# A change to a kernel

A Trainium2 kernel in raw Bass. Each change is traced through the code before it is run; then its result is given, and at the end why.

## The inputs

From the reference program:

~~~python
D_MODEL = 1024
BATCH = 1
SEQ = 1024
DEPTH = 2
DEC_BATCH = 8
DEC_SEQ = 4
PAST_LEN = 8192
PAGE_SIZE = 128
N_EVEN = (DEPTH + 1) // 2
N_ODD = DEPTH // 2
H_A = 4
DK_A = 128
DV_A = 128
CONV_W = 4
CHUNK_A = 64
G_B = 4
DG_B = 128
CHUNK_B = 128
H_C = 4
DK_C = 128
DV_C = 256
CHUNK_C = 64
D_FF = 4 * D_MODEL
EPS = 1e-6
QK_A = H_A * DK_A
V_A = H_A * DV_A
CONV_CH = 2 * QK_A + V_A
W_B = G_B * DG_B
D_IN_EVEN = CONV_CH + V_A + 2 * H_A + 2 * W_B
D_MIX_EVEN = V_A + W_B
QK_C = H_C * DK_C
V_C = H_C * DV_C
D_IN_ODD = 2 * QK_C + V_C + 2 * H_C + V_C
kernel_name = 'hybrid_gdn_sgu_mlstm_step'
~~~

The reference program's inputs, by name, type and shape:

~~~text
x_prompt: float32 [1, 1024, 1024]
x_sample: float32 [8, 4, 1024]
state_gdn: float32 [1, 8, 4, 128, 128]
state_gdn_conv: float32 [1, 8, 3, 1536]
state_mlstm_c: float32 [1, 8, 4, 128, 256]
state_mlstm_n: float32 [1, 8, 4, 128]
state_mlstm_m: float32 [1, 8, 4]
norm_g: float32 [2, 4, 1024]
w_in_even: float32 [1, 1024, 3080]
conv_w: float32 [1, 4, 1536]
a_log: float32 [1, 4]
dt_bias: float32 [1, 4]
gdn_norm_g: float32 [1, 128]
sgu_norm_g: float32 [1, 4, 128]
sgu_w: float32 [1, 4, 128, 128]
sgu_b: float32 [1, 4, 128]
w_out_even: float32 [1, 1024, 1024]
w_in_odd: float32 [1, 1024, 3080]
gate_b_odd: float32 [1, 8]
mlstm_norm_g: float32 [1, 256]
w_out_odd: float32 [1, 1024, 1024]
w_ff1: float32 [2, 1024, 4096]
w_ff2: float32 [2, 4096, 1024]
~~~

## The kernel

This version passes the check below. Parts that the changes do not touch are left out, as marked.

~~~python
from contextlib import ExitStack
import concourse.bass as bass
from concourse import mybir
F32 = mybir.dt.float32
F32R = mybir.dt.float32r
ALU = mybir.AluOpType
ACT = mybir.ActivationFunctionType
P = 128
D = 1024
KT = D // P
NP = 1024
NB, LS = 8, 4
NS = NB * LS
T = NP + NS
TG = 3
N = T // TG
TILES = NP // P
H = 4
DFF = 4 * D
CONVW = 4
NCONV = 12
NCH = 24
GATE0 = 2048
DV = 256
# ... lines 25 to 27 left out
LEVELS = 7
# ... lines 29 to 31 left out
FG = 8
FK = DFF // P // FG
U_IN, U_OUT, U_FF = NCH, KT, FG * 2 * FK
U_LAYER = U_IN + U_OUT + U_FF
J_IN, J_OUT, J_W1, J_W2 = TG * NCH, TG * KT, TG * FK, TG * KT
# ... lines 37 to 42 stand in the diff
          w_in_odd, gate_b_odd, mlstm_norm_g, w_out_odd, w_ff1, w_ff2,
          y_prompt, y_sample, gdn_p, gdn_s, conv_p, conv_s, sguv_s, c_p, c_s, n_p, n_s, m_p, m_s):
    ctx = ExitStack()
    with ctx:
        sems = {}
        def S(name):
            if name not in sems:
                sems[name] = ctx.enter_context(nc.semaphore(name))
            return sems[name]
        def sb(name, shape, dt=F32):
            return ctx.enter_context(nc.sbuf_tensor(name, shape, dt))
        xT = sb("xT", [P, KT, T])
        hhi = sb("hhi", [P, KT, T], F32R)
        hlo = sb("hlo", [P, KT, T], F32R)
        wst = sb("wst", [P, 2, 1024])
        whi = sb("whi", [P, 2, 1024], F32R)
        wlo = sb("wlo", [P, 2, 1024], F32R)
        arena_at = -(-nc.sbuf_base // 32) * 32
        arena = sb("arena", [P, 2 * KT * T])
        ident = sb("ident", [P, P])
        ones = sb("ones", [P, P])
# ... lines 64 to 73 left out
        sel = sb("sel", [H, H, P])
        par = sb("par", [P, P])
# ... lines 76 to 81 left out
        small = sb("small", [P, 8, H])
# ... lines 83 to 85 left out
        epsc = sb("epsc", [P, 1])
        rows4 = sb("rows4", [H, 2, P])
# ... lines 88 to 90 left out
        def B4(i):
            return B[i][:, :].rearrange("p (h n) -> p h n", h=4)
        def carve(*shapes, at=0):
            out = []
            for shape in shapes:
                size = 1
                for s in shape:
                    size *= s
                v = arena[:, at:at + size]
                if len(shape) > 1:
                    names = "abcd"[:len(shape)]
                    v = v.rearrange("p (" + " ".join(names) + ") -> p " + " ".join(names),
                                    **dict(zip(names, shape)))
                out.append(v)
                at += size
            assert at <= 2 * KT * T, at
            return out
        acc, sq2, ssum, lnss, rstd, hf2 = carve((KT, T), (2, T), (T,), (T,), (T,), (2, T))
        half = arena_at + 4 * KT * T
        h1hi = nc.alloc_sbuf_tensor_at("h1hi", [P, FK, T], F32R, offset=half)
        h1lo = nc.alloc_sbuf_tensor_at("h1lo", [P, FK, T], F32R, offset=half + 4 * FK * T)
        x_tm, rows_in = carve((2, D), (P,))
        xc2, cy2, pout2, cs_tm = carve((2, XCW), (2, T), (2, T), (NCONV * P,))
        tail_tm = carve((NCONV * P,), at=KT * T)[0]
        gT = carve((T,), at=(KT + 3) * T)[0]
        csT, tails, cw2 = carve((NCONV, NB * 3), (NCONV, 3 + NB * 3), (2, CONVW), at=(KT + 7) * T)
# ... lines 117 to 123 stand in the diff
            (T,), (T,), (T,), (T,), (T,), (T,), (T,), (NB, LS + 1), (NB, LS + 1), (NB, LS + 1),
            (2 * NB,), (2 * NB,), (2 * NB,), (2 * NB,), (4,), at=ml_at)
# ... lines 126 to 140 stand in the diff
        def ml_map(n, k=0):
            keys = ["X2", "WTm", "E", "QD", "ST", "OF", "KW", "V1", "HN"]
            shapes = [(2, NCH, n), (H, n), (H, n), (H, n), (H, n), (8, n), (H, P), (H, DV + 1), (H, DV)]
# ... lines 144 to 149 left out
        proj = [nc.dram_tensor(f"proj{l}", (NCH, P, T), F32) for l in range(2)]
# ... lines 151 to 153 left out
        def phase_end(eng, who, wait=True):
            phases[who] = phases.get(who, 0) + 1
            eng.drain().then_inc(S("phase_end"), 1)
            if wait:
# ... lines 158 to 168 left out
        def _(sp):
            def load(u, k, src):
                sp.wait_ge(S("w_split"), u + 1)
                dst = wst[:, k % 2, :]
                if len(src.shape) == 3:
                    dst = dst.rearrange("p (a b) -> p a b", a=src.shape[1])
# ... lines 175 to 185 stand in the diff
                with sp.Fori(0, 4) as i:
                    for k in range(2):
                        load(i * 2 + (u + U_IN + k), k, cols_of(w_out[l][0], i * (2 * P) + k * P))
                with sp.Fori(0, FG) as g:
# ... lines 190 to 192 left out
                    for k in range(FK):
                        rows = w_ff2[l][bass.ds(g * (FK * P), FK * P), 2 * k * P:2 * (k + 1) * P]
                        load(g * (2 * FK) + (ug + FK + k), k, rows.rearrange("(t p) n -> p t n", p=P))
        @block.tensor
# ... lines 197 to 219 stand in the diff
                        mm(bank, whi[:, k % 2, t * P:(t + 1) * P], hhi[:, t, tok], start=t == 0, stop=False)
                        mm(bank, whi[:, k % 2, t * P:(t + 1) * P], hlo[:, t, tok], start=False, stop=False)
                    for tg in range(TG):
                        last = mm(B[(k % 2) * TG + tg][:, 0:N], wlo[:, k % 2, t * P:(t + 1) * P],
                                  hhi[:, t, tg * N:(tg + 1) * N], start=False, stop=t == KT - 1)
                        if t == KT - 1:
                            last.then_inc(S("job_done"), 1)
                pe.drain().then_inc(S("w_used"), 1)
            def linear(u0, a0, iters, split0=None):
                with pe.Fori(0, iters) as i:
                    for k in range(2):
                        unit8(i * 2 + (u0 + k), k,
                              lambda j: pe.wait_ge(S("act_evac"), i * BANKS + (a0 + j + 1)),
                              split0 if k == 0 else None)
            def load_x():
                pe.wait_ge(S("ident_ready"), 1)
                pe.wait_ge(S("rows_loaded"), 16 * 6)
                pe.transpose(B[6][:, 0:P], rows_in[:, 0:P], ident[:, :]).then_inc(S("par_T"), 1)
                with pe.Fori(0, TILES // 2) as i:
                    for k in range(2):
                        pe.wait_ge(S(f"x_loaded{k}"), i * 16 + 16)
                        for q in range(2):
                            pe.wait_ge(S("xT_copied"), i * 4 + (2 * k + q + 1))
                            for c in range(4):
                                last = pe.transpose(B[2 * k + q][:, c * P:(c + 1) * P],
                                                    x_tm[:, k, (4 * q + c) * P:(4 * q + c + 1) * P], ident[:, :])
                            last.then_inc(S("x_turned"), 1)
                pe.wait_ge(S("x_loaded0"), 16 * (TILES // 2 + 1))
                for q in range(2):
                    pe.wait_ge(S("xT_copied"), 2 * TILES + q + 1)
                    for c in range(4):
                        last = pe.transpose(B[q][:, c * NS:(c + 1) * NS],
                                            x_tm[0:NS, 0, (4 * q + c) * P:(4 * q + c + 1) * P], ident[0:NS, 0:NS])
                    last.then_inc(S("x_turned"), 1)
# ... lines 254 to 276 left out
            def ff(l):
# ... lines 278 to 280 left out
                with pe.Fori(0, FG) as g:
                    def bank1(j):
                        if j < BANKS:
                            pe.wait_ge(S("dve_evac"), g * J_W2 + (d0 + j + 1))
                        else:
# ... lines 286 to 301 stand in the diff
                pe.wait_ge(S("act_evac"), BANKS + J_IN)
                for c in range(NCONV):
                    last = pe.transpose(B[c // 4][0:27, (c % 4) * P:(c % 4 + 1) * P], tails[:, c, :], ident[:, :])
                last.then_inc(S("tails_T"), 1)
            def gdn_prep():
# ... lines 307 to 312 left out
                mm(B[7][:, 72:104], ones[0:NS, :], gtmp[0:NS, 3, 0:32]).then_inc(S("cum_done"), 1)
# ... lines 314 to 318 left out
                last.then_inc(S("gc_rows"), 1)
                pe.wait_ge(S("sgw_loaded"), 16 * (4 + NB))
                for g in range(H):
# ... lines 322 to 342 stand in the diff
                w("kn")
                for h in range(H):
                    last = mm(B4(3)[0:n, h, 0:n], QH[:, 4 + h, :], QH[:, 4 + h, :])
# ... lines 346 to 386 left out
                w("rhs")
                w("ofb")
# ... lines 389 to 394 stand in the diff
                for h in range(H):
                    mm(B4(4)[0:n, h, :], m["XiT"](h), m["RU"][0:n, h, :], start=True, stop=False)
# ... lines 397 to 414 left out
                if n == P:
                    for h in range(H):
                        last = mm(B4(6)[:, h, :], m["KD"][:, h, :], m["VN"][:, h, :])
# ... lines 418 to 424 stand in the diff
                        pe.wait_ge(S("gs_vm"), h + 1)
                        if h:
# ... lines 427 to 450 left out
            def ml(t, n, k=0, xin=None):
                m = ml_map(n, k)
                X = m["X"]
# ... lines 454 to 477 left out
                for h in range(H):
                    bank = B[(0, 1, 6, 7)[h]]
# ... lines 480 to 507 left out
                for half in range(2):
                    for h in range(H):
                        last = pe.transpose(B4(4 + half)[:, h, 0:n], m["HN"][0:n, h, half * P:(half + 1) * P],
                                            ident[0:n, 0:n])
# ... lines 512 to 517 stand in the diff
                        b = (2 * t + q) % 4
                        if 2 * t + q >= 4:
# ... lines 520 to 523 left out
                        last.then_inc(S("x_turned"), 1)
            load_x()
            for l in range(2):
# ... lines 527 to 539 left out
                gate_turn(l)
                phase_end(pe, "pe")
# ... lines 542 to 550 stand in the diff
                    phase_end(pe, "pe")
                    with pe.Fori(0, TILES // 2) as i:
# ... lines 553 to 560 left out
                phase_end(pe, "pe", wait=False)
# ... lines 562 to 567 left out
        def _(act):
            A_ = act.activation
            def hi(u, k):
                act.wait_ge(S("w_used"), u + 1)
                act.wait_ge(S(f"w_loaded{k % 2}"), 8 * u + (16 - 8 * (k % 2)))
                A_(whi[:, k % 2, :], wst[:, k % 2, :], ACT.Copy).then_inc(S("w_hi"), 1)
            def norm_sq(nn, src, ready, squared=False):
                for c in range(0 if squared else KT):
# ... lines 576 to 578 left out
                    A_(sq2[:, c % 2], src[:, c], ACT.Square).then_inc(S("squared"), 1)
                act.wait_ge(S("sumsq"), nn + 1)
                for tg in range(TG):
                    A_(lnss[:, tg * N:(tg + 1) * N], B[tg][:, 0:N], ACT.Ln, bias=epsc[:, :],
                       scale=1.0 / D).then_inc(S("lnss"), 1)
                act.wait_ge(S("lnss"), TG * (nn + 1))
                A_(rstd[:, :], lnss[:, :], ACT.Exp, scale=-0.5).then_inc(S("rstd"), 1)
            def norm_hi(m):
                for c in range(KT):
# ... lines 588 to 594 stand in the diff
                A_(par[:, :], B[6][:, 0:P], ACT.Copy).then_inc(S("par_ready"), 1)
            def plain_unit(j0, c_par, u, k, s0, func, nb):
                act.wait_ge(S("row_free"), s0)
                for tg in range(TG):
                    act.wait_ge(S("job_done"), j0 + tg + 1)
                    A_(pout2[:, k % 2, tg * N:(tg + 1) * N], B[(k % 2) * TG + tg][:, 0:N], func)\
                        .then_inc(S("act_evac"), 1)
            def in_proj(l):
# ... lines 603 to 607 left out
                def conv(i, k):
                    j = i * 6 + (j0 + k * TG)
                    act.wait_ge(S("tails_ready"), i * 2 + (k + 1))
# ... lines 611 to 664 left out
            def gdn_prep():
# ... lines 666 to 669 left out
                A_(hvec[:, 2, :], hvec[:, 0, :], ACT.Exp).then_inc(S("gexp"), 1)
# ... lines 671 to 674 left out
                A_(gtmp[:, 2, :], gtmp[:, 1, :], ACT.Exp, scale=-1.0).then_inc(S("gp"), 1)
                act.wait_ge(S("gp"), 2)
                A_(gtmp[:, 1, :], gtmp[:, 2, :], ACT.Ln, bias=1.0).then_inc(S("gp"), 1)
                act.wait_ge(S("gc_ready"), 1)
                A_(cols[:, :, 2, :], cols[:, :, 0, :], ACT.Exp).then_inc(S("gexp"), 1)
                act.wait_ge(S("gc_ready"), 2)
                A_(cols[:, :, 3, :], cols[:, :, 3, :], ACT.Exp).then_inc(S("gexp"), 1)
                A_(cols[:, 0:TILES, 4, :], B[7][:, 36:68].rearrange("p (t h) -> p t h", h=H), ACT.Exp)\
                    .then_inc(S("gexp"), 1)
                A_(keepb[:, 0:2, :].rearrange("p a b -> p (a b)"), B[7][:, 72:104], ACT.Exp)\
                    .then_inc(S("gexp"), 1)
                act.wait_ge(S("gc_rows"), 1)
# ... lines 687 to 720 stand in the diff
                s(A_(m["DT"][0:n], m["DT"][0:n], ACT.Exp), "DTe")
                w("vssr")
# ... lines 723 to 728 left out
                for h in range(H):
                    A_(m["RW"][0:n, h, :], B4(5)[0:n, h, :], ACT.Copy, scale=tcol[0:n, 2, h:h + 1])
                    A_(m["KD"][0:n, h, :], B4(5)[0:n, h, :], ACT.Copy, scale=tcol[0:n, 3, h:h + 1])
                    last = A_(m["RU"][0:n, h, :], B4(6)[0:n, h, :], ACT.Copy, scale=tcol[0:n, 1, h:h + 1])
# ... lines 733 to 748 stand in the diff
                act.wait_ge(S("z_ready"), 2)
                z = gtmp[:, 0, :]
                A_(gtmp[:, 1, :], z, ACT.Abs).then_inc(S("mp"), 1)
                act.wait_ge(S("mp"), 1)
                A_(gtmp[:, 2, :], gtmp[:, 1, :], ACT.Exp, scale=-1.0).then_inc(S("mp"), 1)
                act.wait_ge(S("mp"), 2)
                A_(gtmp[:, 1, :], gtmp[:, 2, :], ACT.Ln, bias=1.0).then_inc(S("mp"), 1)
                act.wait_ge(S("m_rows"), 1)
                for b0, dst in ((0, IR), (3, LF)):
                    for q in range(2):
                        A_(dst[0:H, q * 512:(q + 1) * 512], B[b0 + q][0:H, :], ACT.Copy)
                    A_(dst[0:H, NP:T], B[b0 + 2][0:H, 0:NS], ACT.Copy).then_inc(S("m_rows_sb"), 1)
                act.wait_ge(S("m_keep_in"), 1)
                A_(KPR[0:H, :], KPR[0:H, :], ACT.Exp).then_inc(S("m_rows_done"), 1)
# ... lines 763 to 769 left out
            def ml(t, n, k=0, xin=None):
# ... lines 771 to 784 left out
                for h in range(H):
                    act.wait_ge(S("ms_num"), h + 1) if n == NS else (w("num", t + 1) if h == 0 else None)
                    bank = B[(0, 1, 6, 7)[h]]
# ... lines 788 to 808 left out
            for l in range(2):
# ... lines 810 to 831 left out
                A_(gates[0:NS, TILES, :], B[4][0:NS, 64:72], ACT.Copy).then_inc(S("gates_sb"), 1)
                phase()
# ... lines 834 to 842 stand in the diff
                    phase()
                    with act.Fori(0, TILES // 2) as i:
# ... lines 845 to 862 left out
        def _(dve):
# ... lines 864 to 867 left out
            def add_squares(nn):
                for c in range(KT):
                    dve.wait_ge(S("squared"), KT * nn + c + 1)
                    if c == 0:
                        ins = dve.tensor_copy(ssum[:, :], sq2[:, 0])
                    else:
                        dve.wait_ge(S("squares_added"), KT * nn + c)
                        ins = dve.tensor_tensor(ssum[:, :], ssum[:, :], sq2[:, c % 2], ALU.add)
# ... lines 876 to 878 left out
            def pre_norm(nn, m):
# ... lines 880 to 883 left out
                def rest(c):
                    dve.wait_ge(S("h_hi"), KT * m + c + 1)
                    dve.tensor_tensor(hlo[:, c], hf2[:, c % 2], hhi[:, c].bitcast(F32), ALU.subtract)\
                        .then_inc(S("h_split"), 1)
                for c in range(KT):
                    if c >= 2:
                        dve.wait_ge(S("h_split"), KT * m + c - 1)
# ... lines 891 to 895 left out
            def post_norm(nn, added=False):
                if not added:
# ... lines 898 to 909 stand in the diff
                dve.sem_inc(S("tails_ready"), 2)
                dve.sem_inc(S("h1_split"), 2)
                dve.sem_inc(S("xT_copied"), 4)
                dve.memset(epsc[:, :], EPS)
                with dve.Fori(0, TILES // 2) as i:
                    for k in range(2):
                        for q in range(2):
                            dve.wait_ge(S("x_turned"), i * 4 + (2 * k + q + 1))
                            dve.tensor_copy(xT[:, 4 * q:4 * q + 4, bass.ds(i * (2 * P) + k * P, P)],
                                            B4(2 * k + q)).then_inc(S("xT_copied"), 1)
                for q in range(2):
                    dve.wait_ge(S("x_turned"), 2 * TILES + q + 1)
                    dve.tensor_copy(xT[:, 4 * q:4 * q + 4, NP:T],
                                    B[q][:, 0:4 * NS].rearrange("p (c n) -> p c n", c=4)).then_inc(S("xT_copied"), 1)
            def conv_block(i, k):
# ... lines 925 to 938 left out
                for j in range(CONVW):
# ... lines 940 to 942 left out
                    for o, x in parts:
                        if j == 0:
                            ins = dve.tensor_scalar(o, x, cw[:, 0:1], None, ALU.mult)
                        else:
                            ins = dve.scalar_tensor_tensor(o, x, cw[:, j:j + 1], o, ALU.mult, ALU.add)
                    ins.then_inc(S("tap"), 1)
# ... lines 949 to 951 left out
                dve.tensor_copy(tails[:, bass.ds(c, 1), 3:27].rearrange("p a (b s) -> p (a b) s", s=3),
                                smp[:, :, LS:LS + 3]).then_inc(S("tails_ready"), 1)
            def in_proj(l):
                u0 = U0[l]
                if l == 0:
                    dve.memset(xc2[:, :, 0:3], 0.0)
                    dve.wait_ge(S("csT_ready"), 1)
                    lo(0, 0)
                    with dve.Fori(0, 6) as i:
# ... lines 961 to 966 stand in the diff
                else:
                    with dve.Fori(0, NCH // 2) as i:
                        for k in range(2):
                            lo(i * 2 + (u0 + k + 1), (k + 1) % 2)
            def ff_group(l, g, last):
# ... lines 972 to 974 left out
                for k in range(FK):
                    lo(g * (2 * FK) + (u0 + k + 1), (k + 1) % 2)
                    for tg in range(TG):
                        j = k * TG + tg
                        dve.wait_ge(S("h1_hi"), g * J_W1 + (q0 + j + 1))
                        dve.tensor_tensor(relu2[:, j % 2], relu2[:, j % 2], relu2[:, j % 2], ALU.mult)\
                            .then_inc(S("h1_sq"), 1)
                        dve.wait_ge(S("h1_sq"), g * J_W1 + (q0 + j + 1))
# ... lines 983 to 998 left out
            TT, STT = dve.tensor_tensor, dve.scalar_tensor_tensor
# ... lines 1000 to 1028 left out
            def gdn(t, n, lv, lv0):
                m = gdn_map(n)
                X, QH = m["X"], m["QH"]
# ... lines 1032 to 1038 left out
                    last = dve.tensor_copy(m["XX"][0:n, q], bcm(ident[0:n, 0:n], [n, 4, n]))
# ... lines 1040 to 1092 left out
                if n == P:
                    s(TT(St[:, :, :], St[:, :, :], bcl(gl, [P, H, P]), ALU.mult), "sg")
                    w("sg")
                    w("ds")
                    s(TT(St[:, :, :], St[:, :, :], B4(6), ALU.add), "state")
# ... lines 1098 to 1104 stand in the diff
                if n == NS:
                    gls = keepb[:, 0:2, :].rearrange("p a (b h) -> p (a b) h", h=H)
                    for h in range(H):
# ... lines 1108 to 1167 left out
            def ml(t, n, k=0, xin=None):
                m = ml_map(n, k)
                X = m["X"]
# ... lines 1171 to 1239 left out
            for l in range(2):
# ... lines 1241 to 1247 left out
                    dve.sem_inc(S("conv_act"), 2)
# ... lines 1249 to 1260 left out
                else:
                    ml_prep()
                    phase()
                    with dve.Fori(0, TILES // 2) as i:
                        for k in range(2):
# ... lines 1266 to 1276 stand in the diff
                        dve.wait_ge(S("squared"), i * 2 + (KT * (4 * l + 1) + k + 1))
                        dve.wait_ge(S("squares_added"), i * 2 + (KT * (4 * l + 1) + k))
                        dve.tensor_tensor(ssum[:, :], ssum[:, :], sq2[:, k], ALU.add).then_inc(S("squares_added"), 1)
# ... lines 1280 to 1290 left out
        def _(pool):
            dma = pool.dma_start
# ... lines 1293 to 1296 left out
            def step(ins):
                done[0] += 1
                ins.then_inc(S("const_step"), 1)
                pool.wait_ge(S("const_step"), done[0])
# ... lines 1301 to 1338 left out
            def load_x():
                r = rows_in
                step(pool.memset(r[:, :], 0.0))
                dma(r[0:64, :], norm_g.rearrange("l q (c p) -> (l q c) p", p=P)).then_inc(S("rows_loaded"), 16)
                dma(r[64:112, :], conv_w.rearrange("e j (c p) -> (e j c) p", p=P)).then_inc(S("rows_loaded"), 16)
                dma(r[112:113, :], gdn_norm_g).then_inc(S("rows_loaded"), 16)
# ... lines 1345 to 1364 stand in the diff
                    dma(cs_tm[0:24, :], state_gdn_conv[0].rearrange("b j c -> (b j) c")).then_inc(S("wg_loaded"), 16)
                dma(wg[:, :, :], w_in[l][0, :, GATE0:GATE0 + 2 * H].rearrange("(t p) n -> p t n", p=P))\
                    .then_inc(S("wg_loaded"), 16)
                def send(i, c0, k):
                    dst = pr[bass.ds(i * 2 + (c0 + k), 1)].rearrange("a p t -> (a p) t")
                    dma(dst, pout2[:, k]).then_inc(S("stored"), 16)
                    pool.wait_ge(S("stored"), i * 32 + 16 * (l * NCH + c0 + k + 1))
                    pool.sem_inc(S("row_free"), 1)
                if l == 0:
                    with pool.Fori(0, NCONV // 2) as i:
                        for k in range(2):
                            pool.wait_ge(S("conv_act"), i * 2 + (2 + k + 1))
# ... lines 1377 to 1380 left out
                with pool.Fori(0, (NCH - first) // 2) as i:
                    for k in range(2):
                        pool.wait_ge(S("act_evac"), i * 6 + (AE0[l] + BANKS + (first + k + 1) * TG))
                        send(i, first, k)
                if l == 0:
                    pool.wait_ge(S("tails_sb"), 1)
                    dma(conv_p[0, 0], tail_tm[0:3, :]).then_inc(S("state_out"), 16)
                    dma(conv_s[0].rearrange("b j c -> (b j) c"), tail_tm[3:27, :]).then_inc(S("state_out"), 16)
                    pool.wait_ge(S("state_out"), 32)
# ... lines 1390 to 1404 stand in the diff
                src = proj[l][c0:c1, :, bass.ds(t * P, n)].rearrange("c p t -> p c t")
                dma(X[:, c0:c1], src).then_inc(S(name), 16)
            def gdn_early(t, n, X):
                tile_in(0, t, n, X, "g_xin", 0, 12)
                tile_in(0, t, n, X, "g_xin", 20, NCH)
            def gating_v(t, n):
                VB = gdn_map(n)["VB"]
                pool.wait_ge(S("g_vsr"), t + 1)
                pool.tensor_tensor(VB[0:n], VB[0:n], GSG[0:n], ALU.mult).then_inc(S("g_vb"), 1)
            def out_state(m, h):
                cs = m["CS2"][:, h % 2]
                pool.wait_ge(S("ms_upd"), (h + 1) * NB)
                dma(c_s[0, :, h].rearrange("b k v -> k b v"), cs[:, :, 0:DV]).then_inc(S(f"cs_out{h % 2}"), 16)
# ... lines 1418 to 1428 stand in the diff
                in_proj(l)
                phase()
                if l == 0:
                    gdn_prep()
                    phase()
                    X = gdn_map(P)["X"]
# ... lines 1435 to 1451 left out
                    tile_in(0, TILES, NS, m["X"], "g_xgate", 12, 20)
# ... lines 1453 to 1474 left out
                        tile_in(1, k, P, ml_map(P, k)["X"], f"m_xin{k}")
# ... lines 1476 to 1478 left out
                            tile_in(1, i * 2 + (k + 2), P, ml_map(P, k)["X"], f"m_xin{k}")
# ... lines 1480 to 1486 left out
                    tile_in(1, TILES, NS, m["X"], "m_xin0")
# ... lines 1488 to 1509 left out
            for t in range(TILES + 1):
                pool.wait_ge(S("y_copied"), 2 * t + 2)
                n = P if t < TILES else NS
                dst = y_prompt[0, t * P:(t + 1) * P, :] if t < TILES else y_sample.rearrange("b s d -> (b s) d")
# ... lines 1514 to 1538 left out
~~~

## The check

Each version is built for the chip and then run in the instruction-level simulator with its race detector on. The run must end, and the outputs must be finite and agree with the reference within bounds. A version can fail by a data race, a semaphore race, a deadlock, NaN or inf, wrong values, a read of memory that it has not written, or a refusal by the build. The simulator fills memory that was never written with NaN and refuses most reads of bytes that still belong to an earlier tile.

## Change 1, to the kernel above

~~~diff
--- before.py
+++ after.py
@@ -37,6 +37,7 @@
 J_LAYER = J_IN + J_OUT + FG * (J_W1 + J_W2)
 A_LAYER = J_IN + J_OUT + FG * J_W1
 D_LAYER = FG * J_W2
+RS = 384
 BANKS = 6
 def build(nc, x_prompt, x_sample, state_gdn, state_gdn_conv, state_mlstm_c, state_mlstm_n, state_mlstm_m,
           norm_g, w_in_even, conv_w, a_log, dt_bias, gdn_norm_g, sgu_norm_g, sgu_w, sgu_b, w_out_even,
@@ -117,7 +118,7 @@
         St, GR, WT, WTS, BROW, BROWS, GSG, gdn_end = carve(
             (H, P), (T,), (H, P), (H, NS), (H, P), (H, NB, LS), (H, P), (1,))
         gdn_at = 4 * 512 + T + 2 * H * NS
-        sgw_in = carve((H, P), at=8192)[0]
+        sgw_in = carve((H, P), at=6400)[0]
         CN, ROWM, ROWW = carve((H, DV + 1), (T,), (T,))
         ml_at = H * (DV + 1) + 2 * T + 4
         IR, LF, BR, MR, AR, LWR, RST, MSX, D0X, D1X, MPR, MLA, BLA, KPR, fixr = carve(
@@ -126,15 +127,14 @@
         relu2 = sb("relu2", [P, 2, N])
         cum = sb("cum", [P, TILES + 1, 12])
         def gdn_map(n):
-            keys = ["X", "QH", "SQ", "RB", "OF", "DT", "A", "XX", "RW", "KD", "RU", "VN", "ON", "VB"]
-            shapes = [(NCH, n), (8, n), (8, n), (8, n), (8, n), (H, n), (H, n), (2, 2 * 2, n)] + [(H, P)] * 6
+            keys = ["X", "QH", "SQ", "RB", "OF", "DT", "A", "QD", "NW", "XX", "RW", "KD", "RU", "VN", "ON", "VB"]
+            shapes = [(NCH, n), (8, n), (8, n), (8, n), (8, n)] + [(H, n)] * 4 + [(2, 2 * 2, n)] + [(H, P)] * 6
             if n == NS:
                 keys += ["SS", "NWM", "QDM", "VNM"]
                 shapes += [(NB, H, P), (H, NB, NS), (H, NB, NS), (NB, P)]
             m = dict(zip(keys, carve(*shapes, at=gdn_at)))
             m["Dm"], m["E"] = m["SQ"][:, 0:4], m["SQ"][:, 4:8]
-            m["T2"], m["NW"] = m["RB"][:, 0:4], m["RB"][:, 4:8]
-            m["QD"] = m["E"]
+            m["T2"] = m["RB"][:, 0:4]
             m["Xi"] = lambda h: m["XX"][0:n, h // 2, h % 2, :]
             m["XiT"] = lambda h: m["XX"][0:n, h // 2, 2 + h % 2, :]
             return m
@@ -175,11 +175,32 @@
                 sp.dma_start(dst, src).then_inc(S(f"w_loaded{k % 2}"), 16)
             def cols_of(w, c0):
                 return w[:, bass.ds(c0, P)].rearrange("(t p) n -> p t n", p=P)
+            for t in range(2):
+                sp.dma_start(x_tm[:, t, :], x_prompt[0, t * P:(t + 1) * P, :]).then_inc(S(f"x_loaded{t}"), 16)
+            with sp.Fori(0, TILES // 2 - 1) as i:
+                for k in range(2):
+                    sp.wait_ge(S("x_turned"), i * 4 + (2 * k + 2))
+                    sp.dma_start(x_tm[:, k, :], x_prompt[0, bass.ds(i * (2 * P) + (k + 2) * P, P), :])\
+                        .then_inc(S(f"x_loaded{k}"), 16)
+            sp.wait_ge(S("x_turned"), 2 * TILES - 2)
+            sp.dma_start(x_tm[0:NS, 0, :], x_sample.rearrange("b s d -> (b s) d")).then_inc(S("x_loaded0"), 16)
             for l in range(2):
                 u = U0[l]
                 with sp.Fori(0, 8) as i:
                     for k in range(2):
                         load(i * 2 + (u + k), k, cols_of(w_in[l][0], i * (2 * P) + k * P))
+                if l == 0:
+                    sp.wait_ge(S("conv_act"), 2 + NCONV)
+                    sp.wait_ge(S("tails_ready"), 2 + NCONV)
+                    sp.wait_ge(S("filled"), 1)
+                    one = lambda dst, src: sp.dma_start(dst, src).then_inc(S("sgw_loaded"), 16)
+                    one(sgw_in, sgu_w[0].rearrange("g p q -> p g q"))
+                    for b in range(NB):
+                        one(WTS[b * LS:(b + 1) * LS, :, b * LS:(b + 1) * LS],
+                            sgu_w[0, :, 0:LS, 0:LS].rearrange("g p q -> p g q"))
+                    one(BROW[0:1], sgu_b[0:1])
+                    one(GSG, sgu_norm_g.broadcast_to([P, H, P]))
+                    one(BROWS[0:1, :, 0:1, :], sgu_b[0:1, :, 0:LS].unsqueeze(2))
                 with sp.Fori(0, 4) as i:
                     for k in range(2):
                         load(i * 2 + (u + 16 + k), k, cols_of(w_in[l][0], i * (2 * P) + (in_cols(16) + k * P)))
@@ -197,23 +218,29 @@
         def _(pe):
             def mm(out, lhsT, rhs, start=True, stop=True):
                 return pe.matmul(out, lhsT, rhs, start=start, stop=stop)
-            def job(bank, w, tg):
+            def job(kt, bank, w, xhi, xlo, tg):
                 n = 0
-                for (a, b) in ((whi, h1hi), (whi, h1lo), (wlo, h1hi)):
-                    for t in range(FK):
+                for (a, b) in ((whi, xhi), (whi, xlo), (wlo, xhi)):
+                    for t in range(kt):
                         last = mm(B[bank][:, 0:N], w(a, t), b[:, t, tg * N:(tg + 1) * N],
-                                  start=n == 0, stop=n == 3 * FK - 1)
+                                  start=n == 0, stop=n == 3 * kt - 1)
                         n += 1
                 return last
             def w_ready(u):
                 pe.wait_ge(S("w_split"), u + 3)
             def unit8(u, k, wait_bank, split0=None):
                 w_ready(u)
+                if split0 is None:
+                    for tg in range(TG):
+                        wait_bank(k * TG + tg)
+                        last = job(KT, (k % 2) * TG + tg, lambda a, t: a[:, k % 2, t * P:(t + 1) * P], hhi, hlo, tg)
+                        last.then_inc(S("job_done"), 1)
+                    pe.drain().then_inc(S("w_used"), 1)
+                    return
                 for tg in range(TG):
                     wait_bank(k * TG + tg)
                 for t in range(KT):
-                    if split0 is not None:
-                        pe.wait_ge(S("h_split"), split0 + t + 1)
+                    pe.wait_ge(S("h_split"), split0 + t + 1)
                     for tg in range(TG):
                         bank = B[(k % 2) * TG + tg][:, 0:N]
                         tok = slice(tg * N, (tg + 1) * N)
@@ -286,16 +313,18 @@
                             pe.wait_ge(S("act_evac"), g * J_W1 + (a0 + j + 1))
                     for k in range(FK):
                         unit8(g * (2 * FK) + (u0 + k), k, bank1, KT * (2 * l + 1) if k == 0 else None)
-                    pe.wait_ge(S("h1_split"), g * J_W1 + (l * FG * J_W1 + J_W1 + 2))
                     for k in range(FK):
                         w_ready(g * (2 * FK) + (u0 + FK + k))
                         for oc in range(2):
                             for tg in range(TG):
                                 j = (2 * k + oc) * TG + tg
+                                if j < TG:
+                                    pe.wait_ge(S("h1_split"), g * J_W1 + (l * FG * J_W1 + (FK - 1) * TG + tg + 3))
                                 if j >= BANKS:
                                     pe.wait_ge(S("dve_evac"), g * J_W2 + (d0 + j + 1))
-                                job(j % BANKS, lambda a, t: a[:, k % 2, t * 2 * P + oc * P:t * 2 * P + (oc + 1) * P],
-                                    tg).then_inc(S("job_done"), 1)
+                                job(FK, j % BANKS,
+                                    lambda a, t: a[:, k % 2, t * 2 * P + oc * P:t * 2 * P + (oc + 1) * P],
+                                    h1hi, h1lo, tg).then_inc(S("job_done"), 1)
                         pe.drain().then_inc(S("w_used"), 1)
             def conv_tails():
                 pe.wait_ge(S("tails_ready"), 2 + NCONV)
@@ -322,21 +351,25 @@
                     pe.transpose(B4(3)[:, g, :], sgw_in[:, g, :], ident[:, :])
                     last = pe.transpose(B[4][0:NS, g * NS:(g + 1) * NS], WTS[0:NS, g, :], ident[0:NS, 0:NS])
                 last.then_inc(S("sgw_T"), 1)
-            def gdn(t, n, lv, lv0):
+            def gdn_front(t, n):
+                m = gdn_map(n)
+                w = lambda name: pe.wait_ge(S("g_" + name), t + 1)
+                s = lambda ins, name: ins.then_inc(S("g_" + name), 1)
+                w("sq")
+                mm(B4(0)[:, :, 0:n], ones[:, :], m["SQ"][:, 0:4, :])
+                s(mm(B4(1)[:, :, 0:n], ones[:, :], m["SQ"][:, 4:8, :]), "ss")
+                w("gr")
+                for h in range(H):
+                    last = mm(B4(2)[:, h, 0:n], sel[:, h, :], rows4[:, 0, 0:n])
+                s(last, "bc")
+                for g in range(H):
+                    last = pe.transpose(B4(7)[0:n, g, :], m["X"][:, 20 + g, :], ident[:, :])
+                s(last, "vsT")
+            def gdn(t, n, lv, lv0, more=False):
                 m = gdn_map(n)
                 X, QH, SQ, OF = m["X"], m["QH"], m["SQ"], m["OF"]
                 w = lambda name, v=None: pe.wait_ge(S("g_" + name), t + 1 if v is None else v)
                 s = lambda ins, name: ins.then_inc(S("g_" + name), 1) if name else ins
-                w("sq")
-                mm(B4(0)[:, :, 0:n], ones[:, :], SQ[:, 0:4, :])
-                s(mm(B4(1)[:, :, 0:n], ones[:, :], SQ[:, 4:8, :]), "ss")
-                for g in range(H):
-                    last = pe.transpose(B4(7)[0:n, g, :], X[:, 20 + g, :], ident[:, :])
-                s(last, "vsT")
-                w("gr")
-                for h in range(H):
-                    last = mm(B4(2)[:, h, 0:n], sel[:, h, :], rows4[:, 0, 0:n])
-                s(last, "bc")
                 for h in range(H):
                     last = pe.transpose(B4(6)[0:n, h, :], X[:, 8 + h, :], ident[:, :])
                 s(last, "vT")
@@ -389,6 +422,8 @@
                 for h in range(H):
                     last = mm(B4(3)[:, h, 0:n], m["RW"][0:n, h, :], m["XiT"](h))
                 s(last, "w")
+                if more:
+                    gdn_front(t + 1, n)
                 w("state")
                 w("nw")
                 w("qk")
@@ -418,7 +453,7 @@
                     s(last, "ds")
                 w("on")
                 for h in range(H):
-                    last = pe.transpose(B4(7)[:, h, 0:n], m["ON"][0:n, h, :], ident[0:n, 0:n])
+                    last = pe.transpose(B4(4)[:, h, 0:n], m["ON"][0:n, h, :], ident[0:n, 0:n])
                 s(last, "oT")
                 if n == NS:
                     for h in range(H):
@@ -512,6 +547,7 @@
                     s(last, ("z", "oT")[half])
             def store_y():
                 pe.wait_ge(S("x_ready"), 4 * KT)
+                pe.wait_ge(S("x_share"), 4 * KT)
                 for t in range(TILES + 1):
                     n = P if t < TILES else NS
                     for q in range(2):
@@ -542,9 +578,12 @@
                 if l == 0:
                     gdn_prep()
                     phase_end(pe, "pe")
-                    with pe.Fori(0, TILES) as t:
-                        gdn(t, P, LEVELS, lambda v: t * (2 * LEVELS) + v)
+                    gdn_front(0, P)
+                    with pe.Fori(0, TILES - 1) as t:
+                        gdn(t, P, LEVELS, lambda v: t * (2 * LEVELS) + v, more=True)
+                    gdn(TILES - 1, P, LEVELS, lambda v: (TILES - 1) * 2 * LEVELS + v)
                     phase_end(pe, "pe")
+                    gdn_front(TILES, NS)
                     gdn(TILES, NS, LEVELS_S, lambda v: TILES * 2 * LEVELS + v)
                 else:
                     ml_prep()
@@ -588,7 +627,11 @@
                     act.wait_ge(S("h_full"), KT * m + c + 1)
                     A_(hhi[:, c], hf2[:, c % 2], ACT.Copy).then_inc(S("h_hi"), 1)
             def x_ready(l_posts):
-                return lambda c: act.wait_ge(S("x_ready"), KT * (l_posts - 1) + c + 1) if l_posts else None
+                def wait(c):
+                    if l_posts:
+                        act.wait_ge(S("x_ready"), KT * (l_posts - 1) + c + 1)
+                        act.wait_ge(S("x_share"), KT * (l_posts - 1) + c + 1)
+                return wait
             def load_x():
                 act.sem_inc(S("act_evac"), BANKS)
                 act.wait_ge(S("par_T"), 1)
@@ -687,34 +730,53 @@
                 for q in range(2):
                     A_(GR[0:H, q * 512:(q + 1) * 512], B[q][0:H, :], ACT.Copy)
                 A_(GR[0:H, NP:T], B[2][0:H, 0:NS], ACT.Copy)
-            def rms_cols(s, w, ssq, lnv, out, width, n, chain):
-                w(chain)
-                s(A_(lnv, ssq, ACT.Ln, bias=epsc[0:n, :], scale=1.0 / width), chain + "l")
-                w(chain + "l")
-                s(A_(out, lnv, ACT.Exp, scale=-0.5), chain + "r")
-            def gdn(t, n):
+            def rms_cols(t, n):
+                act.wait_ge(S("g_oss"), t + 1)
+                A_(small[0:n, 4, :], small[0:n, 3, :], ACT.Ln, bias=epsc[0:n, :], scale=1.0 / P)\
+                    .then_inc(S("g_ossl"), 1)
+            def rms_exp(t, n):
+                act.wait_ge(S("g_ossl"), t + 1)
+                A_(small[0:n, 5, :], small[0:n, 4, :], ACT.Exp, scale=-0.5).then_inc(S("g_ossr"), 1)
+            def gdn_squares(t, n):
+                m = gdn_map(n)
+                A_(rows4[:, 0, 0:n], GR[0:H, bass.ds(t * P, n)], ACT.Copy).then_inc(S("g_gr"), 1)
+                act.wait_ge(S("g_xin"), (t + 1) * 32)
+                A_(m["SQ"], m["X"][:, 0:8, :], ACT.Square).then_inc(S("g_sq"), 1)
+            def gdn_rms(t, n, end=None):
+                m = gdn_map(n)
+                w = lambda name: act.wait_ge(S("g_" + name), t + 1)
+                s = lambda ins, name: ins.then_inc(S("g_" + name), 1)
+                w("vsT")
+                for g in range(H):
+                    last = A_(m["VB"][0:n, g, :], B4(7)[0:n, g, :], ACT.Square, accum_out=small[0:n, 0, g:g + 1])
+                s(last, "vss")
+                w("ss")
+                A_(m["RB"][:, 0:4], B4(0)[:, :, 0:n], ACT.Ln, bias=epsc[:, :])
+                s(A_(m["RB"][:, 4:8], B4(1)[:, :, 0:n], ACT.Ln, bias=epsc[:, :]), "ln")
+                w("vss")
+                s(A_(small[0:n, 1, :], small[0:n, 0, :], ACT.Ln, bias=epsc[0:n, :], scale=1.0 / P), "vssl")
+                if end is not None:
+                    out_squares(end, n)
+                    rms_cols(end, n)
+                w("ln")
+                s(A_(m["RB"], m["RB"], ACT.Exp, scale=-0.5), "rb")
+                if end is not None:
+                    rms_exp(end, n)
+                w("bc")
+                s(A_(m["E"], B4(2)[:, :, 0:n], ACT.Exp), "E")
+                w("vssl")
+                s(A_(small[0:n, 2, :], small[0:n, 1, :], ACT.Exp, scale=-0.5), "vssr")
+            def out_squares(t, n):
+                m = gdn_map(n)
+                act.wait_ge(S("g_o"), t + 1)
+                for h in range(H):
+                    last = A_(m["ON"][0:n, h, :], B4(5)[0:n, h, :], ACT.Square, accum_out=small[0:n, 3, h:h + 1])
+                last.then_inc(S("g_oss"), 1)
+            def gdn(t, n, more=False):
                 m = gdn_map(n)
                 X = m["X"]
                 w = lambda name, v=None: act.wait_ge(S("g_" + name), t + 1 if v is None else v)
                 s = lambda ins, name: ins.then_inc(S("g_" + name), 1) if name else ins
-                s(A_(rows4[:, 0, 0:n], GR[0:H, bass.ds(t * P, n)], ACT.Copy), "gr")
-                act.wait_ge(S("g_xin"), (t + 1) * 32)
-                s(A_(m["SQ"], X[:, 0:8, :], ACT.Square), "sq")
-                w("vsT")
-                for g in range(H):
-                    last = A_(m["VB"][0:n, g, :], B4(7)[0:n, g, :], ACT.Square, accum_out=small[0:n, 0, g:g + 1])
-                s(last, "vss")
-                w("vss")
-                s(A_(small[0:n, 1, :], small[0:n, 0, :], ACT.Ln, bias=epsc[0:n, :], scale=1.0 / P), "vssl")
-                w("ss")
-                A_(m["RB"][:, 0:4], B4(0)[:, :, 0:n], ACT.Ln, bias=epsc[:, :])
-                s(A_(m["RB"][:, 4:8], B4(1)[:, :, 0:n], ACT.Ln, bias=epsc[:, :]), "ln")
-                w("ln")
-                s(A_(m["RB"], m["RB"], ACT.Exp, scale=-0.5), "rb")
-                w("bc")
-                s(A_(m["E"], B4(2)[:, :, 0:n], ACT.Exp), "E")
-                w("vssl")
-                s(A_(small[0:n, 2, :], small[0:n, 1, :], ACT.Exp, scale=-0.5), "vssr")
                 w("du")
                 s(A_(m["Dm"][0:n], m["Dm"][0:n], ACT.Exp, scale=-1.0), "D")
                 w("dtu")
@@ -733,16 +795,20 @@
                 s(last, "rhs")
                 w("ofb")
                 s(A_(hhi[:, 4:8, bass.ds(t * P, n)], m["OF"][:, 4:8], ACT.Copy), "hib")
+                if more:
+                    w("qd")
+                    gdn_squares(t + 1, n)
                 w("w")
                 w("qn")
                 s(A_(m["NW"], B4(3)[:, :, 0:n], ACT.Copy, scale=-1.0), "nw" if n == P else "nws")
                 w("vnew")
                 s(A_(m["VN"][0:n], B4(4)[0:n], ACT.Copy), "vns")
-                w("o")
-                for h in range(H):
-                    last = A_(m["ON"][0:n, h, :], B4(5)[0:n, h, :], ACT.Square, accum_out=small[0:n, 3, h:h + 1])
-                s(last, "oss")
-                rms_cols(s, w, small[0:n, 3, :], small[0:n, 4, :], small[0:n, 5, :], P, n, "oss")
+                if more:
+                    gdn_rms(t + 1, n, end=t)
+                else:
+                    out_squares(t, n)
+                    rms_cols(t, n)
+                    rms_exp(t, n)
                 w("ofa")
                 s(A_(hhi[:, 0:4, bass.ds(t * P, n)], m["OF"][:, 0:4], ACT.Copy), "hi")
             def ml_prep():
@@ -834,9 +900,14 @@
                 if l == 0:
                     gdn_prep()
                     phase()
-                    with act.Fori(0, TILES) as t:
-                        gdn(t, P)
+                    gdn_squares(0, P)
+                    gdn_rms(0, P)
+                    with act.Fori(0, TILES - 1) as t:
+                        gdn(t, P, more=True)
+                    gdn(TILES - 1, P)
                     phase()
+                    gdn_squares(TILES, NS)
+                    gdn_rms(TILES, NS)
                     gdn(TILES, NS)
                 else:
                     ml_prep()
@@ -898,12 +969,19 @@
                     add_squares(nn)
                 l, q = nn // 4, nn % 4
                 p = nn // 2
+                def share(c):
+                    dve.wait_ge(S("mix_normed"), KT * p + c + 1)
+                    dve.tensor_tensor(xT[:, c, 0:RS], xT[:, c, 0:RS], hf2[:, c % 2, 0:RS], ALU.add)\
+                        .then_inc(S("x_share"), 1)
                 dve.wait_ge(S("rstd"), nn + 1)
                 for c in range(KT):
                     if c >= 2:
                         dve.wait_ge(S("x_ready"), KT * p + c - 1)
                     dve.scalar_tensor_tensor(hf2[:, c % 2], acc[:, c], gain(l, q, c), rstd[:, :], ALU.mult,
                                              ALU.mult).then_inc(S("mix_normed"), 1)
+                    if c:
+                        share(c - 1)
+                share(KT - 1)
             def load_x():
                 dve.sem_inc(S("dve_evac"), BANKS)
                 dve.sem_inc(S("w_split"), 2)
@@ -961,6 +1039,7 @@
                         for k in range(2):
                             lo(i * 2 + (k + 1), (k + 1) % 2)
                             conv_block(i, k)
+                    dve.memset(WTS[0:NS], 0.0).then_inc(S("filled"), 1)
                     with dve.Fori(0, 6) as i:
                         for k in range(2):
                             lo(i * 2 + (12 + k + 1), (k + 1) % 2)
@@ -1098,7 +1177,7 @@
                 w("ossr")
                 s(TT(m["ON"][0:n], B4(5)[0:n], bcl(small[0:n, 5, :], [n, H, P]), ALU.mult), "on")
                 w("oT")
-                s(STT(m["OF"][:, 0:4], B4(7)[:, :, 0:n], par[:, 112:113], X[:, 12:16], ALU.mult, ALU.mult), "ofa")
+                s(STT(m["OF"][:, 0:4], B4(4)[:, :, 0:n], par[:, 112:113], X[:, 12:16], ALU.mult, ALU.mult), "ofa")
                 w("hi")
                 s(TT(hlo[:, 0:4, bass.ds(t * P, n)], m["OF"][:, 0:4],
                      hhi[:, 0:4, bass.ds(t * P, n)].bitcast(F32), ALU.subtract), None)
@@ -1266,11 +1345,11 @@
                             ml(i * 2 + k, P, k, i * 16 + 16)
                     phase()
                     dve.memset(ml_map(NS)["V1"][0:NS, :, DV:DV + 1], 1.0).then_inc(S("filled"), 1)
-                    dve.wait_ge(S("filled"), 2)
+                    dve.wait_ge(S("filled"), 3)
                     ml(TILES, NS, 0, 16 * (TILES // 2 + 1))
                 phase()
                 dve.memset(ssum[:, :], 0.0).then_inc(S("filled"), 1)
-                dve.wait_ge(S("filled"), 2 * l + 1)
+                dve.wait_ge(S("filled"), 2 * l + 2)
                 with dve.Fori(0, KT // 2) as i:
                     for k in range(2):
                         lo(i * 2 + (U0[l] + U_IN + k + 1), (k + 1) % 2)
@@ -1345,20 +1424,11 @@
                 dma(r[113:117, :], sgu_norm_g[0]).then_inc(S("rows_loaded"), 16)
                 dma(r[117:119, :], mlstm_norm_g.rearrange("e (c p) -> (e c) p", p=P)).then_inc(S("rows_loaded"), 16)
                 dma(r[119:123, :], sgu_b[0]).then_inc(S("rows_loaded"), 16)
-                for t in range(2):
-                    dma(x_tm[:, t, :], x_prompt[0, t * P:(t + 1) * P, :]).then_inc(S(f"x_loaded{t}"), 16)
-            def load_x_rest():
-                with pool.Fori(0, TILES // 2 - 1) as i:
-                    for k in range(2):
-                        pool.wait_ge(S("x_turned"), i * 4 + (2 * k + 2))
-                        dma(x_tm[:, k, :], x_prompt[0, bass.ds(i * (2 * P) + (k + 2) * P, P), :])\
-                            .then_inc(S(f"x_loaded{k}"), 16)
-                pool.wait_ge(S("x_turned"), 2 * TILES - 2)
-                dma(x_tm[0:NS, 0, :], x_sample.rearrange("b s d -> (b s) d")).then_inc(S("x_loaded0"), 16)
             def residual(p):
                 for c in range(KT):
                     pool.wait_ge(S("mix_normed"), KT * p + c + 1)
-                    pool.tensor_tensor(xT[:, c], xT[:, c], hf2[:, c % 2], ALU.add).then_inc(S("x_ready"), 1)
+                    pool.tensor_tensor(xT[:, c, RS:T], xT[:, c, RS:T], hf2[:, c % 2, RS:T], ALU.add)\
+                        .then_inc(S("x_ready"), 1)
             def in_proj(l):
                 pr = proj[l]
                 if l == 0:
@@ -1390,15 +1460,6 @@
             def gdn_prep():
                 dma(hvec[:, 0, :], a_log.broadcast_to([P, H])).then_inc(S("hvec_loaded"), 16)
                 dma(hvec[:, 1, :], dt_bias.broadcast_to([P, H])).then_inc(S("hvec_loaded"), 16)
-                dma(sgw_in, sgu_w[0].rearrange("g p q -> p g q")).then_inc(S("sgw_loaded"), 16)
-                step(pool.memset(WTS[0:NS], 0.0))
-                for b in range(NB):
-                    dma(WTS[b * LS:(b + 1) * LS, :, b * LS:(b + 1) * LS],
-                        sgu_w[0, :, 0:LS, 0:LS].rearrange("g p q -> p g q")).then_inc(S("sgw_loaded"), 16)
-                dma(BROW[0:1], sgu_b[0:1]).then_inc(S("sgw_loaded"), 16)
-                dma(GSG, sgu_norm_g.broadcast_to([P, H, P])).then_inc(S("sgw_loaded"), 16)
-                dma(BROWS[0:1, :, 0:1, :], sgu_b[0:1, :, 0:LS].unsqueeze(2))\
-                    .then_inc(S("sgw_loaded"), 16)
                 pool.wait_ge(S("sgw_loaded"), 16 * (4 + NB))
                 step(pool.tensor_copy(BROWS[0:1, :, 1:, :], BROWS[0:1, :, 0:1, :].broadcast_to([1, H, NB - 1, LS])))
             def tile_in(l, t, n, X, name, c0=0, c1=NCH):
@@ -1418,11 +1479,10 @@
                 with nc.allow_non_contiguous_dma("1024 numbers"):
                     dma(n_s[0, :, h].rearrange("b k -> k b").unsqueeze(2), cs[:, :, DV:DV + 1])\
                         .then_inc(S(f"cs_out{h % 2}"), 16)
+            load_x()
             constants()
-            load_x()
             pool.sem_inc(S("w_used"), 2)
             pool.sem_inc(S("row_free"), 2)
-            load_x_rest()
             phase = lambda: phase_end(pool, "pool")
             for l in range(2):
                 phase()
~~~

### Trace

1. Hunks in order.
- `RS = 384` is new.
- `sgw_in` moves from 8192 to 6400.
- `gdn_map` gives `QD` and `NW` their own `(H, n)` blocks.
- SP takes over the `x_tm` loads and the twelve `sgw_loaded` DMAs.
- PE `job` takes `kt`, `xhi`, `xlo`. `unit8` goes per-tg when there is no `split0`. The `h1_split` wait is split per tg.
- PE `gdn_front` is split out, on banks 0, 1, 2 and 7. `oT` moves from bank 7 to bank 4.
- `store_y` and `x_ready` also wait on `x_share`.
- ACT `gdn` is pipelined one tile ahead.
- DVE adds columns 0:384 of `xT`, and Pool adds 384:T.
- DVE memsets `WTS` with a `filled` increment; later `filled` waits grow by one.
- Pool runs `load_x` before `constants`.

2. Arena size: 2·8·1056 = 16896 floats. The fixed part is 4·512 + 1056 + 256 = 3360. For n=128 the map is 3072 + 4096 + 2048 + 1024 + 3072 = 13312, ending at 16672. For n=32 it is 768 + 1024 + 512 + 256 + 3072 + 4096 + 3·1024 = 12800, ending at 16160. Both fit the assert in `carve`.

3. `sgw_in` covers 6400..6912. `XCW` is left out; a row of 3+1024 plus 8·7 sample columns gives 1083. Then `xc2` is 0..2166, `cy2` 2166..4278, `pout2` 4278..6390 and `cs_tm` 6390..7926. Does a still-running plain unit write `sgw_in`? It writes `pout2`, which ends at 6390, so no. `cs_tm` is consumed before conv, since DVE does `wait_ge(S("csT_ready"), 1)`. In the tile phase `X` covers 3360..6432 and overlaps `sgw_in`, but tile loads follow the `phase()` after `gdn_prep`, and the transposes precede it.

4. The other targets are `WTS` 2080..2208, `BROW` to 2720, `BROWS` to 2848 and `GSG` to 3360, all over `xc2` and `cy2`. SP waits `conv_act` 14 and `tails_ready` 14. Both start at 2, so all twelve blocks are finished. `filled` 1 orders the memset before the `WTS` DMAs. DMA count: 1 + 8 + 3 = 12, times 16 = 192 = `16 * (4 + NB)`. Only the full total is waited on. The copies are plain fp32, which the Trainium skill's DMA page allows from SP. No cycle: SP has loaded units 0..15 before it waits, and conv needs at most unit 12.

5. The DVE memset of `WTS[0:NS]` sits right after the last `conv_block`. It covers the first columns of `cy2[0]`, 2166..2208, used by block 10. Has ACT finished reading block 10? DVE needs only block 9's read to reuse `cy2[1]`. What else orders it is in the ACT and DVE conv bodies, left out. If ACT evacuates block 11 after activating block 10, the wait for block 11's input orders it. If ACT evacuates first, nothing printed does. `tails_ready` at `i * 2 + (k + 1)` permits the evacuation after block c−2, so either order is possible. This stays a real risk, not a finding.

6. `filled` values: WTS 1, layer-0 `ssum` 2 against `2 * l + 2` = 2, `V1` 3 against 3, layer-1 `ssum` 4 against 4. They agree.

7. x loads: SP waits `x_turned` i·4+2k+2, so both halves of tile 2i+k are turned before its slot is refilled. The sample waits for 14, which covers tile 6 in slot 0. Each `x_loaded` has one DMA in flight. `rows_loaded` still gets 6·16. `constants` uses the same `step` counter, so its order change keeps the counts matched.

8. `unit8`: three `job_done` per unit as before, and each bank wait precedes its own start matmul. For W2, FK=4 and J_W1=12. The tg=0 wait is 9+3 = 12, less the initial 2, giving 10 splits, job 9 included, which is k=3, tg=0. tg=2 reaches 14, all twelve. Bank 0 last held W1 job 6, finished. Banks 3..5 held jobs 9..11, finished by tg=2. Closed.

9. Residual: DVE and Pool touch disjoint columns. `share(c-1)` waits `mix_normed` KT·p+c, its producer. `hf2[:, c%2]` is rewritten after Pool's `x_ready` wait and after DVE's own earlier `share(c-2)`; the skill's PSUM page gives that queue strict order. The VectorE page's warning concerns read-after-write, which the `mix_normed` wait covers. ACT and PE wait both counters, PE up to 4·KT = 32. The next writes of `hf2` follow `rstd`, which follows those waits.

10. Tile pipeline, t=0. ACT waits `ofb`, writes `hib`, waits `qd`, then writes `rows4` and `SQ` for tile 1. `E` (SQ upper half) was read for `QD`, now a separate block, so PE can still read `QD` for `o`. PE `gdn_front(1)` waits `sq` 2, then writes banks 0, 1, 2 and 7. Bank 7's inversion products were read at `t2s`. The bank of the QK product and DVE's order of `qk` and `qd` are left out. `gr` 2 guards `rows4`.
ACT `gdn_rms(1, end=0)` comes after `vns`. It writes `RB`; `NW` no longer lives there. `vsT` 2 was issued by PE before `vnew`, so there is no cycle. `out_squares(0)` waits `g_o` 1, which needs only `vns` from ACT. `E` for tile 1 waits `bc`, issued after the `ss` matmul that reads SQ.
`g_xin` must reach 64 while tile 0 is unfinished; Pool's early load lines are left out, though `gdn_early` omits just the gate rows 12..19, still needed by tile 0.

11. Tile 1 writes `vT` to bank 6 with no front wait in between. Is `ds` of tile 0 read? PE passed `w("on")` of tile 0, and DVE issues `state` before `on`. Closed. Bank 4 now holds `oT`: its `vnew` was read at `vns`. DVE's `ofa` reads it before DVE can issue `kn` of tile 1, which PE awaits before later writes. For t=6 the front handles tile 7; tile 7 runs with `more=False`; the sample gets its own front after the phase, so each counter ends at 9.

12. Weighing: the counts, space and PSUM reuse that are printed all close. The riskiest access is the DVE memset over `cy2[0]`. Its closing order would be ACT's evacuation of block 11 behind its activation of block 10, in unprinted lines; the failure would be a data race. Second is Pool's early load and the `qd` order. No printed line shows a fault, so the forecast is a pass with clear doubt.

Verdict before the run: it passes the check (chance of passing: 62 in 100).

### Result

The version failed with a data race.

~~~text
RaceCondition: Single-core race (core 0)
WRITE(arena) without proper synchronization with prior op READ(arena) which is DVE instruction #241, but this WRITE is only synchronized with DVE instructions through #240.
Prior Instruction I-6106 : DVE TensorCopy out=[dt.float32@arena_set:R[DVE_tmp_6113][[16896, 128], [1, 3]]] in=[dt.float32@arena_set+2107:[[16896, 128], [1, 3]]]  update:S[conv_done]++1
Current Instruction I-6124 : DVE Memset out=[dt.float32@arena_set+2080:[[16896, 32], [1, 128]]] mode=Const constant=0  update:S[filled]++1
~~~

## Trying a fix

The current instruction, I-6124, is the added DVE memset of `WTS[0:NS]`, writing arena 2080..2207. The prior one, I-6106, is DVE #241: a copy reading 2107..2109 and raising `conv_done`. With the row width 1083 that step 3 infers, 2107 = 1083 + 1024, likely the last three prompt columns of `xc2[1]`, block 11. DVE has waited only through #240, and queue order does not prove that read complete. The printed sample copy raising `tails_ready` follows it in `conv_block`, likely reading 2110..2165, so it is exposed too. `WTS` also covers 2166..2207 of `cy2[0]`, likely read by ACT, as step 5 feared. The memset must wait for all three. `tails_ready` 14 covers both DVE copies, `conv_act` 14 covers ACT. A later memset would starve SP, which needs `filled` before loading unit 16.

~~~diff
--- before.py
+++ after.py
@@ -1040,4 +1040,6 @@
                             lo(i * 2 + (k + 1), (k + 1) % 2)
                             conv_block(i, k)
+                    dve.wait_ge(S("tails_ready"), 2 + NCONV)
+                    dve.wait_ge(S("conv_act"), 2 + NCONV)
                     dve.memset(WTS[0:NS], 0.0).then_inc(S("filled"), 1)
                     with dve.Fori(0, 6) as i:
~~~

Both waits use totals that SP already awaits: 2 initial increments plus 12 blocks. The last `tails_ready` increment follows the reported read on DVE, and the last `conv_act` follows ACT's block work. The new risk is a cycle if ACT's activation of block 11 needs a split beyond unit 12; `lo` has already issued that unit, so this is unlikely. No space or increment changes. The larger doubt is a hidden fault in the tile pipeline or Pool's left-out early loads. Chance of passing: 75 in 100.

The patched version failed with a data race.

~~~text
RaceCondition: Single-core race (core 0)
WRITE(arena) without proper synchronization with prior op READ(arena) which is DVE instruction #769, but this WRITE is only synchronized with DVE instructions through #767.
Prior Instruction I-6458 : DVE TensorTensor wait:S[mix_normed]>=1 out=[dt.float32@xT_set:[[8448, 128], [1, 384]]] in=[dt.float32@xT_set:[[8448, 128], [1, 384]], dt.float32@arena_set+13728:[[16896, 128], [1, 384]]] op=AluOpType.add  update:S[x_share]++1
[cut]
~~~

### A second try, on top of the first

The first try closed its fault: the memset race no longer shows, and another one that it hid does. I-6458, DVE #769, is `share(0)` in `post_norm`, reading 384 columns of `hf2[:, 0]` at 13728 (8448 + 2112 + 3 · 1056). The current instruction is cut; it is likely the `c == 2` write of `hf2[:, 0]`. The order is product 0 (#767), product 1 (#768), `share(0)` (#769), product 2. The last waits only for `x_ready` 1, Pool's add, which itself waited for `mix_normed` 1, hence #767. The change gave `hf2` a second reader without a wait, so step 9's appeal to queue order was wrong. Each product from `c == 2` on must also await `share(c - 2)`, that is `x_share` at `KT * p + c - 1`. Slots 0 and 1 of the next norm are covered by `rstd`, behind ACT's `x_share` waits.

~~~diff
--- before.py
+++ after.py
@@ -978,4 +978,5 @@
                     if c >= 2:
                         dve.wait_ge(S("x_ready"), KT * p + c - 1)
+                        dve.wait_ge(S("x_share"), KT * p + c - 1)
                     dve.scalar_tensor_tensor(hf2[:, c % 2], acc[:, c], gain(l, q, c), rstd[:, :], ALU.mult,
                                              ALU.mult).then_inc(S("mix_normed"), 1)
~~~

At `c`, `share(c - 2)` has already been issued, in iteration `c - 1`, and raises `x_share` to `KT * p + c - 1`; the wait covers the read and cannot block itself. Earlier norms contribute exactly `KT` each, so the count holds for all four. No increment or space changes. The run now reaches the first residual, so the layer-0 tile pipeline has likely passed. What remains is a fault in later layers or wrong values. Chance of passing: 87 in 100.

The patched version passed the check.

The passing run confirms the `x_share` wait; the memset race was already gone after the first try. The second message is cut before its current instruction, so the `c == 2` product as the writer is inferred from the numbers and from the patch that passed. No run tested `conv_act` alone: ACT's reads of `cy2[0]` are a guess at left-out lines. "likely reading 2110..2165" is inexact: with rows of 7, `smp[:, :, LS:LS+3]` starts at 2114. The patch cures both reported faults with real orderings, not run on a chip. DVE gives up running ahead of ACT's block 11.

## Why change 1 failed

The rule that decides both faults: between two compute instructions of the Vector engine, the checker wants a wait or an explicit drain even for a write behind a read.

Before the change neither place had such a pair. Pool cleared `WTS` in `gdn_prep`, after a `phase()` that followed the convolution. In `post_norm` Pool alone did the residual add, so the `x_ready` wait covered every reader of an `hf2` slot. Once DVE took columns 0:384, `x_ready` spoke for Pool's half and nothing spoke for DVE's.

Harm on a chip is unclear. The Trainium skill's VectorE page says that a drain normally holds the next instruction until the pipe is empty, though one that is not held can start earlier, and that the drain is no data-visibility fence. Its measured stale reads are of a read after a write; both faults here are a write after a read.

The trace in hindsight. Step 5 stopped at the right line but checked only 42 of the 128 floats. It placed the memset on "the first columns of `cy2[0]`, 2166..2208" and asked only about the Scalar engine. Step 3 had put `xc2` at 0..2166, so 2080..2166 is the end of `xc2[1]`, block 11's input. The printed `tails` copy with `.then_inc(S("tails_ready"), 1)` stands before the memset with no wait between, which was enough to show a race. The Scalar-side doubt may be real too; no run shows it alone, and the patched version waits on `conv_act`.

Step 9 closed a same-engine overwrite on queue order, and the second run reported a race over `share(0)`'s read. It granted that the skill's warning concerns read-after-write, but took that as leave to drop the wait for a write after a read. The patched version supplies that wait. Step 12's "No printed line shows a fault" was therefore false: the `hf2` pair could be found in printed lines.

To carry over. When a memset or write moves to another engine and lands on reused arena bytes, or an engine gains a share of a read, map the whole range onto every earlier view. Then find a semaphore wait for each earlier reader, and for readers on the same engine a wait or an explicit drain, because this checker did not accept queue order alone here.
